# A change to a kernel

A Trainium2 kernel in Tile. Each change is traced through the code before it is run; then its result is given, and at the end why.

## The inputs

From the reference program:

~~~python
D_MODEL = 1024
BATCH = 1
SEQ = 512
DEPTH = 2
CHUNK = 64
N_B_LAYERS = DEPTH // 2
N_A_LAYERS = DEPTH - N_B_LAYERS
SSM_EXPAND = 2
SSM_D_INNER = SSM_EXPAND * D_MODEL
SSM_HEAD_DIM = 64
SSM_HEADS = SSM_D_INNER // SSM_HEAD_DIM
SSM_GROUPS = 8
SSM_HEADS_PER_GROUP = SSM_HEADS // SSM_GROUPS
SSM_STATE = 128
SSM_CONV = 4
SSM_CONV_DIM = SSM_D_INNER + 2 * SSM_GROUPS * SSM_STATE
SSM_IN_DIM = 2 * SSM_D_INNER + 2 * SSM_GROUPS * SSM_STATE + SSM_HEADS
SSD_CHUNK = CHUNK
DT_MIN = 0.001
DT_MAX = 0.1
DIFF_HEAD_DIM = 64
DIFF_V_DIM = 2 * DIFF_HEAD_DIM
DIFF_HEADS = D_MODEL // DIFF_V_DIM
DIFF_WIDTH = DIFF_HEADS * DIFF_V_DIM
KV_DIM = DIFF_HEADS * 2 * DIFF_HEAD_DIM + DIFF_WIDTH
Q_BLOCK = 128
ALIBI_MAX_EXP = 8.0
EPS = 1e-5
kernel_name = "yoco_mamba2_diffattn_alibi_trunk"
_drawn_inputs = setup_inputs
def setup_inputs(seed: int = 0) -> dict:
    key = jax.random.key(seed)
    ks = jax.random.split(key, 18)
    f32 = jnp.float32
    def nrm(k, shape, scale):
        return jax.random.normal(k, shape, f32) * scale
    def gain(k, shape):
        return 1.0 + 0.05 * jax.random.normal(k, shape, f32)
    x = jax.random.normal(ks[0], (BATCH, SEQ, D_MODEL), f32)
    a_norm_g = gain(ks[1], (N_A_LAYERS, D_MODEL))
    a_w_in = nrm(ks[2], (N_A_LAYERS, D_MODEL, SSM_IN_DIM), D_MODEL ** -0.5)
    a_conv_w = nrm(ks[3], (N_A_LAYERS, SSM_CONV, SSM_CONV_DIM), SSM_CONV ** -0.5)
    a_conv_b = nrm(ks[4], (N_A_LAYERS, SSM_CONV_DIM), 0.01)
    u = jax.random.uniform(ks[5], (N_A_LAYERS, SSM_HEADS), f32)
    dt0 = jnp.exp(u * (math.log(DT_MAX) - math.log(DT_MIN)) + math.log(DT_MIN))
    a_dt_bias = dt0 + jnp.log(-jnp.expm1(-dt0))
    a_a_log = jnp.log(jax.random.uniform(ks[6], (N_A_LAYERS, SSM_HEADS), f32, 1.0, 16.0))
    a_d_skip = gain(ks[7], (N_A_LAYERS, SSM_HEADS))
    a_gate_norm_g = gain(ks[8], (N_A_LAYERS, SSM_D_INNER))
    a_w_out = nrm(ks[9], (N_A_LAYERS, SSM_D_INNER, D_MODEL), SSM_D_INNER ** -0.5)
    kv_norm_g = gain(ks[10], (D_MODEL,))
    w_kv = nrm(ks[11], (D_MODEL, KV_DIM), D_MODEL ** -0.5)
    b_norm_g = gain(ks[12], (N_B_LAYERS, D_MODEL))
    b_w_in = nrm(ks[13], (N_B_LAYERS, D_MODEL, 2 * DIFF_WIDTH), D_MODEL ** -0.5)
    b_lambda = nrm(ks[14], (N_B_LAYERS, 4, DIFF_HEAD_DIM), 0.1)
    b_sub_g = gain(ks[15], (N_B_LAYERS, DIFF_V_DIM))
    b_w_out = nrm(ks[16], (N_B_LAYERS, DIFF_WIDTH, D_MODEL), DIFF_WIDTH ** -0.5)
    final_norm_g = gain(ks[17], (D_MODEL,))
    return {"x": x, "a_norm_g": a_norm_g, "a_w_in": a_w_in, "a_conv_w": a_conv_w,
            "a_conv_b": a_conv_b, "a_dt_bias": a_dt_bias, "a_a_log": a_a_log,
            "a_d_skip": a_d_skip, "a_gate_norm_g": a_gate_norm_g, "a_w_out": a_w_out,
            "kv_norm_g": kv_norm_g, "w_kv": w_kv, "b_norm_g": b_norm_g, "b_w_in": b_w_in,
            "b_lambda": b_lambda, "b_sub_g": b_sub_g, "b_w_out": b_w_out,
            "final_norm_g": final_norm_g}
def setup_inputs(seed=0):
    import zlib
    import numpy as np
    out = dict(_drawn_inputs(seed))
    spreads = {}
    factors = {'a_conv_b': 5.005, 'kv_norm_g': 3.068, 'b_norm_g': 3.04, 'b_sub_g': 4.391}
    for name, (base, spread) in spreads.items():
        noise = np.random.default_rng([zlib.crc32(name.encode()), seed]).standard_normal(out[name].shape)
        drawn = base * np.exp(spread * noise) if base else spread * noise
        out[name] = __import__('jax').numpy.asarray(drawn.astype(out[name].dtype))
    for name, factor in factors.items():
        out[name] = (out[name] * factor).astype(out[name].dtype)
    return out
~~~

## The kernel

This version passes the check below.

~~~python
import math
from contextlib import ExitStack
import concourse.bass as bass
import concourse.tile as tile
from concourse import mybir
from concourse.masks import make_identity
from concourse._compat import with_exitstack
F32 = mybir.dt.float32
F32R = mybir.dt.float32r
I32 = mybir.dt.int32
AF = mybir.ActivationFunctionType
ALU = mybir.AluOpType
AX = mybir.AxisListType
PSUM = bass.MemoryType.PSUM
P = 128
S = 512
D = 1024
NT = S // P
KD = D // P
G = 8
R = 4
HD = 64
H = 32
NQ = 4
DH = 8
EPS = 1e-5
LAM0 = 0.8 - 0.6 * math.exp(-0.3)
BIG = 1e30
ROOT2 = (1024.0 / 27.0) ** 2
ORDER_B = "v0 k0k1 q0t0 q1t1 k2k3 q2t2 v1 q3t3 k4k5 q4t4 v2 q5t5 k6k7 q6t6 b0 v3 q7t7 b1 c2 c3".split()
C_CW, C_CB, C_GA, C_GK, C_GB, C_GG, C_SG, C_DTB, C_AL = 0, 128, 160, 168, 176, 184, 200, 201, 202
N_PAR = 203
class Ordered:
    def __init__(self, tc, engine):
        self.tc, self.engine, self.on = tc, engine, False
    def __getattr__(self, name):
        op = getattr(self.engine, name)
        def call(*args, **kw):
            i = op(*args, **kw)
            if self.on:
                self.tc.keep_in_program_order(i)
            return i
        return call
@with_exitstack
def trunk(ctx, tc, x, x_t, par, w_dt, w_in, w_out, w_kvqg, w_bo, d_skip, lam_qk, fin_g, out):
    nc = tc.nc
    V, A, T = (Ordered(tc, e) for e in (nc.vector, nc.scalar, nc.tensor))
    GP = nc.gpsimd
    const = ctx.enter_context(tc.tile_pool(name="const", bufs=1))
    res = ctx.enter_context(tc.tile_pool(name="res", bufs=1))
    wp = ctx.enter_context(tc.tile_pool(name="wp", bufs=2))
    small = ctx.enter_context(tc.tile_pool(name="small", bufs=2))
    psum = ctx.enter_context(tc.tile_pool(name="psum", bufs=1, space=PSUM))
    def mm_bank(name):
        return psum.tile([P, 512], F32, tag="mm", name=name, bufs=4)
    turns = [0, 1]
    def ss_bank(name):
        turns[0] += 1
        tag = "mm" if turns[0] % turns[1] >= 3 else "ss"
        return psum.tile([P, 512], F32, tag=tag, name=name, bufs=3 if tag == "ss" else 4)
    def long_bank(name):
        return psum.tile([P, 512], F32, tag="long", name=name)
    order_a = "z0 g0 g1 z1 g2 g3 z2 g4 o0 g5 z3 g6 g7 o1 o2 o3".split()
    segs = []
    for it in order_a + ORDER_B:
        segs += [(it[0], int(it[1]) if len(it) == 2 else it, k) for k in range(2 if it[0] in "zgo" else 1)]
    prm = const.tile([P, N_PAR], F32, name="prm")
    nc.scalar.dma_start(prm[:], par)
    x_tok = res.tile([P, NT, D], F32, name="x_tok")
    ident = const.tile([P, P], F32, name="ident")
    make_identity(nc, ident)
    sg1 = const.tile([P, 1], F32, name="sg1")
    def source(seg):
        kind, a, b = seg
        if kind == "z":
            return w_in[a * 6 + b], [prm[:, C_GA + 4 * b + i:C_GA + 4 * b + i + 1] for i in range(4)]
        if kind == "g":
            return w_in[(a // 2) * 6 + 2 + (a % 2) * 2 + b], [prm[:, C_GA + 4 * b + i:C_GA + 4 * b + i + 1] for i in range(4)]
        if kind == "o":
            return w_out[a * 2 + b], [prm[:, C_GG + 4 * a + i:C_GG + 4 * a + i + 1] for i in range(4)]
        if kind in "bc":
            return w_bo[a], None
        name = f"v{a}" if kind == "v" else a
        at = C_GK if kind in "vk" else C_GB
        return w_kvqg[[i for i in ORDER_B if i[0] not in "bc"].index(name)], [prm[:, at + i:at + i + 1] for i in range(8)]
    ready = {}
    fetched = [0]
    def load(i):
        seg = segs[i]
        src, gains = source(seg)
        nk = 8 if seg[0] in "vkqt" else 4
        w = 2048 // nk
        raw = wp.tile([P, nk, w], F32, tag="raw", name=f"raw{i}", bufs=2)
        fetched[0] += 1
        def split():
            pool, tags = (bp, ("dec", "dec")) if seg == ("o", 3, 1) else (wp, ("whi", "wlo"))
            hi, lo = (pool.tile([P, nk, w], F32R, tag=tag, name=f"{n}{i}", bufs=2) for n, tag in zip(("whi", "wlo"), tags))
            ready[seg] = (hi, lo)
            def head(k):
                if gains:
                    A.activation(hi[:, k, :], raw[:, k, :], AF.Copy, scale=gains[k])
                else:
                    A.copy(hi[:, k, :], raw[:, k, :])
            def rest(k):
                if gains:
                    V.scalar_tensor_tensor(out=lo[:, k, :], in0=raw[:, k, :], scalar=gains[k],
                                           in1=hi[:, k, :].bitcast(F32), op0=ALU.mult, op1=ALU.subtract)
                else:
                    V.tensor_tensor(out=lo[:, k, :], in0=raw[:, k, :], in1=hi[:, k, :].bitcast(F32), op=ALU.subtract)
            return [(head, rest, k) for k in range(nk)]
        if i == 0:
            for k in range(nk):
                load_x(k)
                nc.sync.dma_start(raw[:, k, :], src[:, k * w:(k + 1) * w])
        else:
            nc.sync.dma_start(raw.rearrange("p k n -> p (k n)"), src)
        return split
    def lay(piece):
        head, rest, k = piece[:3]
        head(k)
        rest(k)
    def fetch(upto):
        while fetched[0] < min(upto, len(segs)):
            for piece in load(fetched[0])():
                lay(piece)
    def use(seg):
        fetch(segs.index(seg) + 3)
        return ready.pop(seg)
    loaded = {}
    pieces = []
    clock = [0]
    put_off = []
    def later(n, fn):
        put_off.append((clock[0] + n, fn))
    def flush():
        while put_off:
            put_off.sort(key=lambda e: e[0])
            put_off.pop(0)[1]()
    def use_b(seg, first=None, pace=None):
        i = segs.index(seg)
        while pieces:
            lay(pieces.pop(0))
        if i + 2 < len(segs) and fetched[0] == i + 2:
            loaded[i + 2] = load(i + 2)
        if seg == ("o", 3, 0):
            for piece in loaded.pop(i + 2)():
                lay(piece)
        if i + 1 in loaded:
            new = loaded.pop(i + 1)()
            pace = pace or 32 // len(new)
            pieces.extend(p + (pace if k else first or pace,) for k, p in enumerate(new))
        return ready.pop(seg)
    def paced(gen):
        at = 0
        for n in gen:
            at += n
            clock[0] += n
            put_off.sort(key=lambda e: e[0])
            while put_off and put_off[0][0] <= clock[0]:
                put_off.pop(0)[1]()
            if pieces and at >= pieces[0][3]:
                lay(pieces.pop(0))
                at = 0
            yield n
    def mm3(ps, lhs, rhs, first, last):
        (lh, ll), (rh, rl) = lhs, rhs
        T.matmul(ps, lhsT=lh, rhs=rh, start=first, stop=False)
        T.matmul(ps, lhsT=lh, rhs=rl, start=False, stop=False)
        T.matmul(ps, lhsT=ll, rhs=rh, start=False, stop=last)
    def rsqrt(v, n, tag, bufs=2):
        y = small.tile([P, n], F32, tag=f"{tag}_y", name=f"{tag}_y", bufs=bufs)
        c = small.tile([P, n], F32, tag=f"{tag}_c", name=f"{tag}_c", bufs=bufs)
        iy = small.tile([P, n], I32, tag=f"{tag}_i", name=f"{tag}_i", bufs=bufs)
        def vyy():
            if n == 1:
                V.scalar_tensor_tensor(out=c, in0=y, scalar=v, in1=y, op0=ALU.mult, op1=ALU.mult)
            else:
                V.tensor_tensor(out=c, in0=y, in1=v, op=ALU.mult)
                V.tensor_tensor(out=c, in0=c, in1=y, op=ALU.mult)
        V.tensor_scalar(out=iy, in0=v.bitcast(I32), scalar1=1, scalar2=None, op0=ALU.logical_shift_right)
        V.tensor_scalar(out=y.bitcast(I32), in0=iy, scalar1=-1.0, scalar2=float(0x5F3759DF - 2 ** 31), op0=ALU.mult, op1=ALU.add)
        vyy()
        V.scalar_tensor_tensor(out=c, in0=c, scalar=-10.0 / 3.0, in1=c, op0=ALU.add, op1=ALU.mult)
        V.scalar_tensor_tensor(out=y, in0=c, scalar=5.0, in1=y, op0=ALU.add, op1=ALU.mult)
        vyy()
        V.scalar_tensor_tensor(out=y, in0=c, scalar=-64.0 / 3.0, in1=y, op0=ALU.add, op1=ALU.mult)
        return y
    def root1(ss, vb, k, tag):
        s, y, c, nv = (small.tile([P, 1], F32, tag=f"{tag}_{i}", name=f"{tag}_{i}", bufs=2) for i in "sycn")
        A.activation(s, ss, AF.Sqrt, scale=k, bias=vb)
        def rest():
            V.tensor_scalar(out=nv, in0=ss, scalar1=-k, scalar2=vb, op0=ALU.mult, op1=ALU.subtract)
            V.reciprocal(y, s)
            V.tensor_scalar(out=c, in0=y, scalar1=nv, scalar2=y, op0=ALU.mult, op1=ALU.mult)
            V.tensor_scalar(out=y, in0=c, scalar1=3.0, scalar2=y, op0=ALU.add, op1=ALU.mult)
            return y
        return rest
    def run(gen):
        for _ in gen:
            pass
    done = set()
    dense = [None]
    def fill(n):
        for _ in range(n):
            next(dense[0], None)
    def until(key):
        while key not in done:
            next(dense[0], None)
    def squares(ss, t, sq=None):
        if sq is None:
            sq = small.tile([P, D], F32, tag="wide", name=f"sq{t}", bufs=2)
        A.activation(sq, x_tok[:, t, :], AF.Square, accum_out=ss[:, t:t + 1])
    def scales(tag, ss):
        V.tensor_scalar(out=ss, in0=ss, scalar1=ROOT2 / D, scalar2=ROOT2 * EPS, op0=ALU.mult, op1=ALU.add)
        col = res.tile([P, NT], F32, tag="r_col", name=f"{tag}r_col")
        V.tensor_copy(col, rsqrt(ss, NT, "y"))
        w = small.tile([P, NT + 1, P], F32, tag="wide", name=f"{tag}diag", bufs=2)
        GP.memset(w[:, NT], 1.0)
        for t in range(NT):
            GP.tensor_tensor(out=w[:, t], in0=ident, in1=col[:, t:t + 1].to_broadcast([P, P]), op=ALU.mult)
        ps = long_bank(f"{tag}ps_r")
        T.matmul(ps, lhsT=w[:, NT], rhs=w[:, 0:NT].rearrange("p t n -> p (t n)"), start=True, stop=True)
        row = res.tile([P, S], F32, tag="r_row", name=f"{tag}r_row")
        A.copy(row, ps)
        return col, row
    def turn_rows(tag, t, xn, hh, hl):
        for b in range(2):
            ps = ss_bank(f"{tag}tp{t}_{b}")
            for i in range(4):
                k = 4 * b + i
                T.transpose(ps[:, i * P:(i + 1) * P], xn[:, k * P:(k + 1) * P], ident)
            psv = ps.rearrange("p (k n) -> p k n", n=P)
            oh = hh[:, 4 * b:4 * b + 4, t * P:(t + 1) * P]
            A.copy(oh, psv)
            later(2, lambda b=b, psv=psv, oh=oh: V.tensor_tensor(out=hl[:, 4 * b:4 * b + 4, t * P:(t + 1) * P], in0=psv,
                                                                 in1=oh.bitcast(F32), op=ALU.subtract))
    def new_h(tag):
        return [res.tile([P, KD, S], F32R, tag=f"hT_{i}", name=f"{tag}_{i}") for i in ("hi", "lo")]
    def tok_mm(ps, t, b, w):
        tk = slice(t * P, (t + 1) * P)
        for k in range(4):
            kk = 4 * b + k
            mm3(ps, (hh[:, kk, tk], hl[:, kk, tk]), (w[0][:, k, :], w[1][:, k, :]), b == 0 and k == 0, b == 1 and k == 3)
            yield
    hh, hl = new_h("a")
    sctx = ExitStack()
    sm = sctx.enter_context(tc.tile_pool(name="setup", bufs=1))
    bctx = ExitStack()
    bp = bctx.enter_context(tc.tile_pool(name="bp", bufs=1))
    bp2 = bctx.enter_context(tc.tile_pool(name="bp2", bufs=2))
    zt = {}
    yT = {}
    conv_out = {}
    def z_out(j, t, ps):
        zs = bp2.tile([P, 512], F32, tag="zs", name=f"zs{j}_{t}", bufs=6)
        A.activation(zs, ps, AF.Silu, scale=r_col[:, t:t + 1])
        zt[j, t] = zs
    warm = ss_bank("warm")
    for i in range(24):
        T.transpose(warm[:, 0:P], ident, ident)
    xt = [bp2.tile([P, 2, S], F32, tag="yl", name=f"xt{i}", bufs=4) for i in range(4)]
    def load_x(k):
        nc.sync.dma_start(xt[k // 2][:, k % 2, :], x_t[:, k, :])
    def split_x(k):
        A.copy(hh[:, k, :], xt[k // 2][:, k % 2, :])
        V.tensor_tensor(out=hl[:, k, :], in0=xt[k // 2][:, k % 2, :], in1=hh[:, k, :].bitcast(F32), op=ALU.subtract)
    first = load(0)()
    wh, wl = ready.pop(("z", 0, 0))
    for k in range(4, KD):
        load_x(k)
    pz0 = [mm_bank(f"pz0_{t}") for t in range(NT)]
    V.on = A.on = True
    for k in range(4):
        split_x(k)
        lay(first[k])
    V.on = A.on = False
    for k in range(4):
        for t in range(NT):
            tk = slice(t * P, (t + 1) * P)
            mm3(pz0[t], (hh[:, k, tk], hl[:, k, tk]), (wh[:, k, :], wl[:, k, :]), k == 0, False)
    for k in range(4, KD):
        split_x(k)
    fetch(2)
    for t in range(NT):
        nc.sync.dma_start(x_tok[:, t, :], x[t * P:(t + 1) * P, :])
    ss = sm.tile([P, NT], F32, name="ass")
    for t in range(NT):
        squares(ss, t)
    r_col, r_row = scales("a", ss)
    V.tensor_scalar(out=sg1, in0=prm[:, C_SG:C_SG + 1], scalar1=0.5 * (1.0 - LAM0), scalar2=None, op0=ALU.mult)
    dtw_raw = sm.tile([P, KD, H], F32, name="dtw_raw")
    nc.sync.dma_start(dtw_raw[:], w_dt)
    dwh = bp2.tile([P, KD, NQ, H], F32R, tag="yh", name="dwh", bufs=4)
    dwl = bp2.tile([P, KD, NQ, H], F32R, tag="yl", name="dwl", bufs=4)
    for k in range(KD):
        src = dtw_raw[:, k, :].unsqueeze(1).to_broadcast([P, NQ, H])
        gk = prm[:, C_GA + k:C_GA + k + 1]
        A.activation(dwh[:, k], src, AF.Copy, scale=gk)
        V.scalar_tensor_tensor(out=dwl[:, k], in0=src, scalar=gk, in1=dwh[:, k].bitcast(F32), op0=ALU.mult, op1=ALU.subtract)
    ps_dt = ss_bank("ps_dt")
    for k in range(KD):
        mm3(ps_dt, (dwh[:, k].rearrange("p c h -> p (c h)"), dwl[:, k].rearrange("p c h -> p (c h)")),
            (hh[:, k, :], hl[:, k, :]), k == 0, k == KD - 1)
    pre = sm.tile([P, P], F32, name="pre")
    for c in range(NQ):
        sl = slice(c * H, (c + 1) * H)
        V.tensor_tensor(out=pre[sl, :], in0=ps_dt[sl, c * P:(c + 1) * P], in1=r_row[sl, c * P:(c + 1) * P], op=ALU.mult)
    V.tensor_scalar(out=pre, in0=pre, scalar1=prm[:, C_DTB:C_DTB + 1], scalar2=None, op0=ALU.add)
    e1 = sm.tile([P, P], F32, name="e1")
    A.activation(e1, pre, AF.Abs)
    A.activation(e1, e1, AF.Exp, scale=-1.0)
    q1 = sm.tile([P, P], F32, name="q1")
    V.tensor_scalar(out=q1, in0=e1, scalar1=2.0, scalar2=None, op0=ALU.add)
    V.reciprocal(q1, q1)
    V.tensor_tensor(out=q1, in0=q1, in1=e1, op=ALU.mult)
    q2 = sm.tile([P, P], F32, name="q2")
    V.tensor_tensor(out=q2, in0=q1, in1=q1, op=ALU.mult)
    pl = sm.tile([P, P], F32, name="pl")
    V.tensor_scalar(out=pl, in0=q2, scalar1=2.0 / 17.0, scalar2=None, op0=ALU.mult)
    for m in (15, 13, 11, 9, 7, 5, 3):
        V.scalar_tensor_tensor(out=pl, in0=pl, scalar=2.0 / m, in1=q2, op0=ALU.add, op1=ALU.mult)
    V.scalar_tensor_tensor(out=pl, in0=pl, scalar=2.0, in1=q1, op0=ALU.add, op1=ALU.mult)
    dtp = sm.tile([P, P], F32, name="dtp")
    V.scalar_tensor_tensor(out=dtp, in0=pre, scalar=0.0, in1=pl, op0=ALU.max, op1=ALU.add)
    ea = sm.tile([P, 1], F32, name="ea")
    A.activation(ea, prm[:, C_AL:C_AL + 1], AF.Exp)
    adt = sm.tile([P, P], F32, name="adt")
    V.tensor_scalar(out=adt, in0=dtp, scalar1=ea, scalar2=-1.0, op0=ALU.mult, op1=ALU.mult)
    ones = sm.tile([P, P], F32, name="ones")
    GP.memset(ones, 1.0)
    acs = sm.tile([P, P], F32, name="acs")
    V.tensor_tensor_scan(out=acs, data0=ones, data1=adt, initial=0.0, op0=ALU.mult, op1=ALU.add)
    acs_d = tc.dram_tile([H, NQ, P], F32, name="acs_d")
    for c in range(NQ):
        nc.sync.dma_start(acs_d[:, c, :], acs[c * H:(c + 1) * H, :])
    toe = sm.tile([P, P], F32, name="toe")
    A.activation(toe, acs, AF.Exp, scale=-1.0, bias=acs[:, P - 1:P])
    dsk = const.tile([P, H], F32, name="dsk")
    nc.scalar.dma_start(dsk[:], d_skip.partition_broadcast(P))
    w0 = use(("z", 0, 1))
    for t in range(NT):
        run(tok_mm(pz0[t], t, 1, w0))
        z_out(0, t, pz0[t])
    ps_tt = ss_bank("ps_tt")
    for i, src in enumerate((dtp, acs, toe)):
        T.transpose(ps_tt[:, i * P:(i + 1) * P], src, ident)
    tok = const.tile([P, 4, NQ, H], F32, name="tok")
    V.tensor_copy(tok[:, 0:3].rearrange("p a c h -> p (a c h)"), ps_tt[:, 0:3 * P])
    A.activation(tok[:, 3], tok[:, 1], AF.Exp)
    dt_tok, acs_tok, toe_tok, eacs_tok = (tok[:, i] for i in range(4))
    def z_proj(j):
        pz = [mm_bank(f"pz{j}_{t}") for t in range(NT)]
        for b in range(2):
            w = use(("z", j, b))
            for t in range(NT):
                yield from tok_mm(pz[t], t, b, w)
                if b:
                    z_out(j, t, pz[t])
    def conv(ps, ft, name, bufs):
        xc = bp2.tile([P, S], F32, tag=f"xc_{name}", name=f"xc{ft}", bufs=bufs)
        cw = [prm[:, C_CW + 4 * ft + k:C_CW + 4 * ft + k + 1] for k in range(4)]
        u = small.tile([P, S], F32, tag="wide", name=f"u{ft}", bufs=2)
        V.tensor_tensor(out=u, in0=ps, in1=r_row, op=ALU.mult)
        A.activation(xc, u, AF.Identity, scale=cw[3], bias=prm[:, C_CB + ft:C_CB + ft + 1])
        for k in (2, 1, 0):
            d = 3 - k
            V.scalar_tensor_tensor(out=xc[:, d:], in0=u[:, :S - d], scalar=cw[k], in1=xc[:, d:], op0=ALU.mult, op1=ALU.add)
        A.activation(xc, xc, AF.Silu)
        return xc
    def group_proj(g):
        pg = [mm_bank(f"pg{g}_{i}") for i in range(4)]
        fts = [(16 + g, "b", 1), (24 + g, "c", 2), (2 * g, "x0", 1), (2 * g + 1, "x1", 1)]
        outs = []
        for b in range(2):
            wh, wl = use(("g", g, b))
            for i in range(4):
                cs = slice(i * P, (i + 1) * P)
                for k in range(4):
                    kk = 4 * b + k
                    mm3(pg[i], (wh[:, k, cs], wl[:, k, cs]), (hh[:, kk, :], hl[:, kk, :]),
                        b == 0 and k == 0, b == 1 and k == 3)
                    yield
                if b:
                    outs.append(conv(pg[i], *fts[i]))
        conv_out[g] = outs
    def out_mm(po, j, t, w):
        tk = slice(t * P, (t + 1) * P)
        for k in range(4):
            yh, yl = yT[2 * j + k // 2]
            mm3(po, (yh[:, k % 2, tk], yl[:, k % 2, tk]), (w[0][:, k, :], w[1][:, k, :]), k == 0, k == 3)
            yield
    def out_proj(j):
        for n in range(2 if j < 3 else 1):
            w = (use if j < 3 else use_b)(("o", j, n))
            ns = slice(n * 512, (n + 1) * 512)
            for t in range(NT):
                po = mm_bank(f"po{j}_{n}_{t}")
                yield from out_mm(po, j, t, w)
                V.tensor_tensor(out=x_tok[:, t, ns], in0=po, in1=x_tok[:, t, ns], op=ALU.add)
                if j == 3:
                    sq = small.tile([P, S], F32, tag="wide", name=f"sq3_{t}", bufs=2)
                    A.activation(sq, x_tok[:, t, ns], AF.Square, accum_out=bss[:, 0, t:t + 1])
    def stream_a():
        for it in order_a[1:]:
            j = int(it[1])
            yield from {"z": z_proj, "g": group_proj, "o": out_proj}[it[0]](j)
            done.add(it)
        while True:
            yield
    bss = small.tile([P, 2, NT], F32, name="bss", bufs=1)
    decs = {}
    def decays(j):
        for g in (2 * j, 2 * j + 1):
            hs = slice(R * g, R * g + R)
            dec = bp.tile([P, R, NQ, P], F32, tag="dec", name=f"dec{g}", bufs=2)
            nc.sync.dma_start(dec.rearrange("p h c l -> p (h c l)"),
                                acs_d[hs].rearrange("h c l -> (h c l)").partition_broadcast(P))
            een = small.tile([P, R, 2], F32, tag="een", name=f"een{g}")
            GP.tensor_copy(een, dec[:, :, 1:3, P - 1])
            for h in range(R):
                GP.tensor_tensor(out=dec[:, h], in0=dec[:, h], in1=acs_tok[:, :, R * g + h].unsqueeze(2).to_broadcast([P, NQ, P]), op=ALU.subtract)
                GP.affine_select(out=dec[:, h], in_=dec[:, h], compare_op=ALU.is_ge, fill=-BIG, base=0,
                                 pattern=[[0, NQ], [1, P]], channel_multiplier=-1)
            decs[g] = (dec, een)
        for g in (2 * j, 2 * j + 1):
            dec, een = decs[g]
            A.activation(een, een, AF.Exp)
            for h in range(0, R, 2):
                A.activation(dec[:, h:h + 2], dec[:, h:h + 2], AF.Exp)
    def ssd(g):
        bc, cc, x0, x1 = conv_out.pop(g)
        xc = (x0, x1)
        dec, een = decs.pop(g)
        hs = slice(R * g, R * g + R)
        pcb = long_bank(f"pcb{g}")
        for c in range(NQ):
            cs = slice(c * P, (c + 1) * P)
            T.matmul(pcb[:, cs], lhsT=bc[:, cs], rhs=cc[:, cs], start=True, stop=True)
        pbt = ss_bank(f"pbt{g}")
        for c in range(3):
            T.transpose(pbt[:, c * P:(c + 1) * P], bc[:, c * P:(c + 1) * P], ident)
        bt = bp.tile([P, 3, P], F32, tag="bt", name=f"bt{g}")
        A.copy(bt.rearrange("p c n -> p (c n)"), pbt[:, 0:3 * P])
        xdt = bp.tile([P, NQ, R, HD], F32, tag="xdt", name=f"xdt{g}")
        dx = bp.tile([P, NQ, R, HD], F32, tag="dx", name=f"dx{g}")
        for j in range(2):
            pxt = ss_bank(f"pxt{g}_{j}")
            for c in range(NQ):
                T.transpose(pxt[:, c * P:(c + 1) * P], xc[j][:, c * P:(c + 1) * P], ident)
            pv = pxt.rearrange("p (c h e) -> p c h e", h=2, e=HD)
            h2 = slice(R * g + 2 * j, R * g + 2 * j + 2)
            V.tensor_tensor(out=xdt[:, :, 2 * j:2 * j + 2, :], in0=pv, in1=dt_tok[:, :, h2].unsqueeze(3).to_broadcast([P, NQ, 2, HD]), op=ALU.mult)
            V.tensor_tensor(out=dx[:, :, 2 * j:2 * j + 2, :], in0=pv,
                            in1=dsk[:, h2].unsqueeze(1).unsqueeze(3).to_broadcast([P, NQ, 2, HD]), op=ALU.mult)
        xe = bp.tile([P, 3, R, HD], F32, tag="xe", name=f"xe{g}")
        for c in range(3):
            GP.tensor_tensor(out=xe[:, c], in0=xdt[:, c], in1=toe_tok[:, c, hs].unsqueeze(2).to_broadcast([P, R, HD]), op=ALU.mult)
        for h in range(R):
            V.tensor_tensor(out=dec[:, h], in0=dec[:, h], in1=pcb.rearrange("p (c l) -> p c l", l=P), op=ALU.mult)
        hst = bp.tile([P, 3, R, HD], F32, tag="hst", name=f"hst{g}")
        hsf = hst.rearrange("p c h e -> p c (h e)")
        psA = ss_bank(f"psA{g}")
        for c in range(2):
            T.matmul(psA[:, c * 256:(c + 1) * 256], lhsT=bt[:, c, :], rhs=xe[:, c].rearrange("p h e -> p (h e)"), start=True, stop=True)
        A.copy(hsf[:, 0], psA[:, 0:256])
        GP.tensor_tensor(out=hst[:, 1], in0=hst[:, 0], in1=een[:, :, 0:1].to_broadcast([P, R, HD]), op=ALU.mult)
        V.tensor_tensor(out=hsf[:, 1], in0=psA[:, 256:512], in1=hsf[:, 1], op=ALU.add)
        psB = ss_bank(f"psB{g}")
        T.matmul(psB[:, 0:256], lhsT=bt[:, 2, :], rhs=xe[:, 2].rearrange("p h e -> p (h e)"), start=True, stop=True)
        GP.tensor_tensor(out=hst[:, 2], in0=hst[:, 1], in1=een[:, :, 1:2].to_broadcast([P, R, HD]), op=ALU.mult)
        V.tensor_tensor(out=hsf[:, 2], in0=psB[:, 0:256], in1=hsf[:, 2], op=ALU.add)
        ss4 = small.tile([P, NQ], F32, tag="ss4", name=f"ss4{g}")
        tmp = bp.tile([P, NQ, R, HD], F32, tag="tmp", name=f"tmp{g}")
        pyd = []
        for q in range(2):
            pyd.append(ss_bank(f"pyd{g}_{q}"))
            for c in (2 * q, 2 * q + 1):
                for h in range(R):
                    o = (c % 2) * 256 + h * HD
                    T.matmul(pyd[q][:, o:o + HD], lhsT=dec[:, h, c, :], rhs=xdt[:, c, h, :], start=True, stop=True)
            dq = dx[:, 2 * q:2 * q + 2].rearrange("p c h e -> p c (h e)")
            V.tensor_tensor(out=dq, in0=pyd[q].rearrange("p (c e) -> p c e", c=2), in1=dq, op=ALU.add)
        if g % 2 and g < G - 1:
            decays((g + 1) // 2)
        po1 = ss_bank(f"po1{g}")
        T.matmul(po1[:, 256:512], lhsT=cc[:, P:2 * P], rhs=hsf[:, 0], start=True, stop=True)
        po2 = ss_bank(f"po2{g}")
        for c in (2, 3):
            T.matmul(po2[:, (c - 2) * 256:(c - 1) * 256], lhsT=cc[:, c * P:(c + 1) * P], rhs=hsf[:, c - 1], start=True, stop=True)
        V.tensor_tensor(out=tmp[:, 1], in0=po1[:, 256:512].rearrange("p (h e) -> p h e", e=HD),
                        in1=eacs_tok[:, 1, hs].unsqueeze(2).to_broadcast([P, R, HD]), op=ALU.mult)
        V.tensor_tensor(out=tmp[:, 2:4], in0=po2.rearrange("p (c h e) -> p c h e", h=R, e=HD),
                        in1=eacs_tok[:, 2:4, hs].unsqueeze(3).to_broadcast([P, 2, R, HD]), op=ALU.mult)
        zo = (g % 2) * 256
        u = dx.rearrange("p c h e -> p c (h e)")
        tm = tmp.rearrange("p c h e -> p c (h e)")
        for c in range(NQ):
            if c:
                GP.tensor_tensor(out=u[:, c], in0=u[:, c], in1=tm[:, c], op=ALU.add)
            V.tensor_tensor(out=u[:, c], in0=u[:, c], in1=zt[g // 2, c][:, zo:zo + 256], op=ALU.mult)
            A.activation(tm[:, c], u[:, c], AF.Square, accum_out=ss4[:, c:c + 1])
        v4 = small.tile([P, NQ], F32, tag="v4", name=f"v4{g}")
        V.tensor_scalar(out=v4, in0=ss4, scalar1=ROOT2 / 256.0, scalar2=ROOT2 * EPS, op0=ALU.mult, op1=ALU.add)
        r4 = rsqrt(v4, NQ, "y")
        for c in range(NQ):
            A.activation(tm[:, c], u[:, c], AF.Copy, scale=r4[:, c:c + 1])
        yh = bp2.tile([P, 2, S], F32R, tag="yh", name=f"yh{g}", bufs=4)
        yl = bp2.tile([P, 2, S], F32R, tag="yl", name=f"yl{g}", bufs=4)
        for j in range(2):
            pyt = ss_bank(f"pyt{g}_{j}")
            for c in range(NQ):
                T.transpose(pyt[:, c * P:(c + 1) * P], tm[:, c, j * P:(j + 1) * P], ident)
            A.copy(yh[:, j, :], pyt)
            V.tensor_tensor(out=yl[:, j, :], in0=pyt, in1=yh[:, j, :].bitcast(F32), op=ALU.subtract)
        yT[g] = (yh, yl)
    decays(0)
    dense[0] = stream_a()
    for g in range(G):
        until(f"g{g}")
        ssd(g)
    until("o3")
    hh, hl = new_h("b")
    done.clear()
    xn = {}
    def row_norm(t, po):
        y = x_tok[:, t, 512:D]
        def square():
            xn[t] = small.tile([P, D], F32, tag="wide", name=f"xn{t}", bufs=2)
            A.activation(xn[t][:, 512:D], y, AF.Square, accum_out=bss[:, 1, t:t + 1])
            rest = root1(bss[:, 1, t:t + 1], bss[:, 0, t:t + 1], 4.0 / D, "b")
            later(3, lambda: root(rest))
        def root(rest):
            r = rest()
            later(2, lambda: A.activation(xn[t], x_tok[:, t], AF.Copy, scale=r))
        later(1, lambda: V.tensor_tensor(out=y, in0=po, in1=y, op=ALU.add))
        later(3, square)
    def last_rows():
        w = use_b(("o", 3, 1), pace=2)
        for t in range(NT):
            po = mm_bank(f"po3_1_{t}")
            for _ in out_mm(po, 3, t, w):
                yield 2
            row_norm(t, po)
    due = [0.0]
    def beside(n):
        due[0] += n
        while due[0] > 0:
            due[0] -= next(dense[0], due[0])
    T.on = V.on = A.on = True
    later(9, lambda: V.tensor_scalar(out=bss[:, 0], in0=bss[:, 0], scalar1=4.0 / D, scalar2=4.0 * EPS, op0=ALU.mult, op1=ALU.add))
    dense[0] = paced(last_rows())
    beside(24)
    turn_rows("b", 0, xn[0], hh, hl)
    run(dense[0])
    turn_rows("b", 1, xn[1], hh, hl)
    bctx.close()
    sctx.close()
    turns[:] = [0, 4]
    cp = ctx.enter_context(tc.tile_pool(name="cp", bufs=1))
    cp2 = ctx.enter_context(tc.tile_pool(name="cp2", bufs=2))
    v_sb = cp.tile([P, NT, D], F32, name="v_sb")
    def v_proj(n):
        wh, wl = use_b(("v", n, 0), *((18, 2) if n == 0 else ()))
        cs = slice(n * 256, (n + 1) * 256)
        for t in range(NT):
            pv = mm_bank(f"pv{n}_{t}")
            tk = slice(t * P, (t + 1) * P)
            for k in range(KD):
                mm3(pv[:, 0:256], (hh[:, k, tk], hl[:, k, tk]), (wh[:, k, :], wl[:, k, :]), k == 0, k == KD - 1)
                yield 1
            A.copy(v_sb[:, t, cs], pv[:, 0:256])
    q_lo = [cp.tile([P, 2, S], F32R, name=f"q_lo{i}") for i in range(2)]
    kT, qT, gT, oT = {}, {}, {}, {}
    def feat_proj(pair):
        wh, wl = use_b((pair[0], pair, 0))
        for i in range(2):
            kind, h = pair[2 * i], int(pair[2 * i + 1])
            pf = mm_bank(f"p{kind}{h}")
            cs = slice(i * P, (i + 1) * P)
            for k in range(KD):
                mm3(pf, (wh[:, k, cs], wl[:, k, cs]), (hh[:, k, :], hl[:, k, :]), k == 0, k == KD - 1)
                yield 2
            if kind == "t":
                th = small.tile([P, S], F32, tag="wide", name=f"th{h}", bufs=2)
                A.activation(th, pf, AF.Tanh, scale=0.5)
                gt = cp2.tile([P, S], F32, tag="gt", name=f"gt{h}", bufs=3)
                V.scalar_tensor_tensor(out=gt, in0=th, scalar=1.0, in1=pf, op0=ALU.add, op1=ALU.mult)
                gT[h] = gt
            else:
                two = cp2.tile([P, 2, S], F32R, tag=f"{kind}2", name=f"{kind}2_{h}", bufs=4 if kind == "k" else 2)
                for m in range(2):
                    own, far = slice(64 * m, 64 * m + 64), slice(64 - 64 * m, 128 - 64 * m)
                    A.copy(two[own, m, :], pf[own, :])
                    if kind == "q":
                        A.copy(two[far, m, :], pf[own, :])
                    V.tensor_tensor(out=two[far, m, :] if kind == "k" else q_lo[h % 2][own, m, :], in0=pf[own, :],
                                    in1=two[own, m, :].bitcast(F32), op=ALU.subtract)
                (kT if kind == "k" else qT)[h] = two
            done.add(f"{kind}{h}")
    def bo_mm(pb, w, h, t, n):
        oh, ol = oT[h]
        tk = slice(t * P, (t + 1) * P)
        k = h % 2
        mm3(pb, (oh[:, tk], ol[:, tk]), (w[0][:, 2 * k + n, :], w[1][:, 2 * k + n, :]), k == 0, k == 1)
    def b_out(p):
        w = use_b(("b", p, 0))
        for t in range(NT):
            for n in range(2):
                ns = slice(n * 512, (n + 1) * 512)
                pb = mm_bank(f"pb{p}_{t}_{n}")
                for k in range(2):
                    bo_mm(pb, w, 2 * p + k, t, n)
                    yield 2
                V.tensor_tensor(out=x_tok[:, t, ns], in0=pb, in1=x_tok[:, t, ns], op=ALU.add)
    def stream_b():
        for it in ORDER_B:
            if it[0] == "c":
                yield from rows()
                return
            yield from b_out(int(it[1])) if it[0] == "b" else v_proj(int(it[1])) if it[0] == "v" else feat_proj(it)
            done.add(it)
    st = {}
    def scores(h, t):
        if t == 0:
            bias = cp2.tile([P, S], F32, tag="bias", name=f"bias{h}")
            V.tensor_scalar(out=bias, in0=dist, scalar1=-(2.0 ** (2 - h)), scalar2=None, op0=ALU.mult)
            st[h] = (bias, small.tile([P, 2, NT], F32, tag="mx", name=f"mx{h}"),
                     small.tile([P, 2, NT], F32, tag="sums", name=f"sums{h}"), [],
                     small.tile([P, NT], F32, tag="ratio", name=f"ratio{h}"), long_bank(f"po{h}"), [],
                     cp2.tile([P, NT, P], F32, tag="on", name=f"on{h}", bufs=2),
                     small.tile([P, NT], F32, tag="o_ss", name=f"o_ss{h}"))
        bias, mx, sums, s = st[h][0:4]
        k2, q2, ql = kT[h], qT[h], q_lo[h % 2]
        n = (t + 1) * P
        tq = slice(t * P, (t + 1) * P)
        s.append([cp2.tile([P, S], F32, tag=f"s{i}", name=f"s{h}_{t}_{i}", bufs=2) for i in range(2)])
        for i in range(2):
            ps = ss_bank(f"sc{h}_{t}_{i}")
            T.matmul(ps[:, :n], lhsT=q2[:, i, tq], rhs=k2[:, i, :n], start=True, stop=False)
            T.matmul(ps[:, :n], lhsT=ql[:, i, tq], rhs=k2[:, i, :n], start=False, stop=True)
            so = s[t][i][:, :n]
            V.tensor_tensor_reduce(out=so, in0=ps[:, :n], in1=bias[:, S - n:], scale=-0.125, scalar=3e38,
                                   op0=ALU.add, op1=ALU.min, accum_out=mx[:, i, t:t + 1])
            A.activation(so, so, AF.Exp, scale=-1.0, bias=mx[:, i, t:t + 1], accum_out=sums[:, i, t:t + 1])
    def turn(h, t):
        sums, s, c, po, wT = st[h][2:7]
        n = (t + 1) * P
        ct = c[:, t:t + 1]
        V.reciprocal(ct, sums[:, 1, t:t + 1])
        V.scalar_tensor_tensor(out=ct, in0=ct, scalar=nlam, in1=sums[:, 0, t:t + 1], op0=ALU.mult, op1=ALU.mult)
        w = s[t][0][:, :n]
        V.scalar_tensor_tensor(out=w, in0=s[t][1][:, :n], scalar=ct, in1=w, op0=ALU.mult, op1=ALU.add)
        pt = ss_bank(f"pt{h}_{t}")
        for b in range(t + 1):
            T.transpose(pt[:, b * P:(b + 1) * P], w[:, b * P:(b + 1) * P], ident)
        wT.append(cp2.tile([P, S], F32, tag="wT", name=f"wT{h}_{t}"))
        A.copy(wT[t][:, :n], pt[:, :n])
    def values(h, t):
        po, wT, on, ss = st[h][5:9]
        for b in range(t + 1):
            T.matmul(po[:, t * P:(t + 1) * P], lhsT=wT[t][:, b * P:(b + 1) * P], rhs=v_sb[:, b, h * P:(h + 1) * P], start=b == 0, stop=b == t)
        A.copy(on[:, t], po[:, t * P:(t + 1) * P])
        sq = cp2.tile([P, P], F32, tag="sq", name=f"sq{h}_{t}")
        A.activation(sq, on[:, t], AF.Square, accum_out=ss[:, t:t + 1])
    def norm_tile(h, t, beside_root=lambda: None):
        sums = st[h][2]
        po, wT, on, ss = st[h][5:9]
        vb = small.tile([P, 1], F32, tag="vb", name=f"vb{h}_{t}", bufs=2)
        V.tensor_scalar(out=vb, in0=sums[:, 0, t:t + 1], scalar1=4.0 * EPS, scalar2=sums[:, 0, t:t + 1], op0=ALU.mult, op1=ALU.mult)
        rest = root1(ss[:, t:t + 1], vb, 4.0 / P, "o1")
        beside_root()
        r = rest()
        A.activation(on[:, t], on[:, t], AF.Copy, scale=r)
    def norm_head(h, a=0, b=NT):
        sums = st[h][2]
        po, wT, on, ss = st[h][5:9]
        tag = "o" if b - a == NT else f"o{b - a}_"
        v = small.tile([P, b - a], F32, tag=f"{tag}_v", name=f"o_v{h}_{a}", bufs=2 if b - a == NT else 1)
        V.scalar_tensor_tensor(out=v, in0=sums[:, 0, a:b], scalar=ROOT2 * EPS, in1=sums[:, 0, a:b], op0=ALU.mult, op1=ALU.mult)
        V.scalar_tensor_tensor(out=v, in0=ss[:, a:b], scalar=ROOT2 / P, in1=v, op0=ALU.mult, op1=ALU.add)
        r = rsqrt(v, b - a, tag, 2 if b - a == NT else 1)
        V.tensor_tensor(out=on[:, a:b], in0=on[:, a:b], in1=r.unsqueeze(2).to_broadcast([P, b - a, P]), op=ALU.mult)
    def gate_head(h, a=0, b=NT):
        on = st[h][7]
        pt = ss_bank(f"pot{h}_{a}")
        cs = slice(a * P, b * P)
        for t in range(a, b):
            T.transpose(pt[:, t * P:(t + 1) * P], on[:, t, :], ident)
        if a == 0:
            oT[h] = [cp2.tile([P, S], F32R, tag=f"o{i}", name=f"o{i}{h}", bufs=4) for i in "hl"]
        oh, ol = oT[h]
        og = pt if b - a < NT else cp2.tile([P, S], F32, tag="og", name=f"og{h}_{a}", bufs=1)
        V.scalar_tensor_tensor(out=og[:, cs], in0=pt[:, cs], scalar=sg1[:, 0:1], in1=gT[h][:, cs], op0=ALU.mult, op1=ALU.mult)
        A.copy(oh[:, cs], og[:, cs])
        V.tensor_tensor(out=ol[:, cs], in0=og[:, cs], in1=oh[:, cs].bitcast(F32), op=ALU.subtract)
    dense[0] = paced(stream_b())
    due[0] = 0.0
    beside(8)
    turn_rows("b", 2, xn[2], hh, hl)
    beside(8)
    turn_rows("b", 3, xn[3], hh, hl)
    beside(16)
    flush()
    disti = cp2.tile([P, S], I32, tag="og", name="disti", bufs=1)
    GP.iota(disti, pattern=[[-1, S]], base=S - P, channel_multiplier=1)
    dist = cp.tile([P, S], F32, name="dist")
    V.tensor_copy(dist, disti)
    A.activation(dist, dist, AF.Abs)
    GP.memset(dist[0:64, S - 64:S], BIG)
    for i in range(2):
        for m in range(2):
            GP.memset(q_lo[i][64 - 64 * m:128 - 64 * m, m, :].bitcast(F32), 0.0)
    lq = cp2.tile([P, 4, 64], F32, tag="gt", name="lq", bufs=3)
    nc.sync.dma_start(lq.rearrange("p a d -> p (a d)"), lam_qk.rearrange("a d -> (a d)").partition_broadcast(P))
    lqv = lq.rearrange("p (a b) d -> p a b d", b=2)
    lp = lqv[:, :, 0]
    V.tensor_tensor(out=lp, in0=lqv[:, :, 0], in1=lqv[:, :, 1], op=ALU.mult)
    ls = small.tile([P, 2], F32, name="ls", bufs=1)
    V.reduce_sum(ls, lp, axis=AX.X)
    A.activation(ls, ls, AF.Exp)
    nlam = small.tile([P, 1], F32, name="nlam", bufs=1)
    V.scalar_tensor_tensor(out=nlam, in0=ls[:, 1:2], scalar=-LAM0, in1=ls[:, 0:1], op0=ALU.add, op1=ALU.subtract)
    V.on = A.on = False
    ot = []
    fss = small.tile([P, NT, 2], F32, tag="f_ss", name="fss", bufs=1)
    def rows():
        ws = {0: use_b(("c", 2, 0), 1, 2)}
        pb = {}
        for t, n, hs in ((0, 0, (4, 5)), (1, 0, (4, 5)), (0, 1, (4, 5)), (1, 1, (4, 5)),
                         (2, 0, (4, 5)), (0, 0, (6,)), (1, 0, (6,)), (0, 1, (6,)), (1, 1, (6,)), (2, 0, (6,)),
                         (0, 0, (7,)), (0, 1, (7,)), (1, 0, (7,)), (1, 1, (7,)),
                         (2, 1, (4, 5, 6)), (3, 0, (4, 5, 6)), (2, 0, (7,)), (2, 1, (7,)),
                         (3, 1, (4, 5, 6)), (3, 0, (7,)), (3, 1, (7,))):
            if n not in ws:
                ws[n] = use_b(("c", 3, 0))
            if (t, n) not in pb:
                pb[t, n] = (ss_bank if (t, n) == (2, 0) else mm_bank)(f"pc{t}_{n}")
            tk = slice(t * P, (t + 1) * P)
            for h in hs:
                oh, ol = oT[h]
                mm3(pb[t, n], (oh[:, tk], ol[:, tk]), (ws[n][0][:, h - 4, :], ws[n][1][:, h - 4, :]), h == 4, h == 7)
                yield 2
            if hs == (7,):
                add(t, n, pb[t, n])
    def half(t, n):
        hs = slice(n * 512, (n + 1) * 512)
        return x_tok[:, t, hs], fg[:, hs], ot[t][:, hs], out[t * P:(t + 1) * P, hs]
    def add(t, n, ps):
        y, f, o, dst = half(t, n)
        V.tensor_tensor(out=y, in0=ps, in1=y, op=ALU.add)
        A.activation(ps, y, AF.Square, accum_out=fss[:, t, n:n + 1])
    def last_root(t):
        vb = small.tile([P, 1], F32, tag="vb", name=f"fvb{t}", bufs=2)
        V.tensor_scalar(out=vb, in0=fss[:, t, 0:1], scalar1=4.0 / D, scalar2=4.0 * EPS, op0=ALU.mult, op1=ALU.add)
        return root1(fss[:, t, 1:2], vb, 4.0 / D, "f")
    def scale(t, n, r):
        y, f, o, dst = half(t, n)
        A.activation(o, y, AF.Copy, scale=r)
        GP.tensor_tensor(out=o, in0=o, in1=f, op=ALU.mult)
        nc.sync.dma_start(dst, o)
    def scale_v(t, n, r):
        y, f, o, dst = half(t, n)
        V.scalar_tensor_tensor(out=o, in0=y, scalar=r, in1=f, op0=ALU.mult, op1=ALU.mult)
        nc.sync.dma_start(dst, o)
    until("q0t0")
    due[0] = 0.0
    last = None
    for h in range(DH):
        for t in range(NT):
            share = (13.0, 15.3, 17.6, 19.35)[t]
            if (h, t) == (DH - 1, 2):
                break
            scores(h, t)
            beside(share / 3)
            if h > 1 and t == 0:
                gate_head(h - 2)
            if last:
                turn(*last)
            beside(share * 2 / 3)
            if last:
                values(*last)
                if t == 0:
                    norm_head(h - 1)
            last = h, t
    h = DH - 1
    turns[:] = [0, 1]
    fg = res.tile([P, D], F32, tag="hT_lo", name="fg")
    nc.sync.dma_start(fg[:], fin_g.partition_broadcast(P))
    scores(h, 2)
    beside(6)
    gate_head(h - 1)
    turn(h, 1)
    beside(4)
    values(h, 1)
    norm_head(h, 0, 2)
    beside(7.6)
    scores(h, 3)
    ot += [cp2.tile([P, D], F32, tag="k2", name=f"ot{t}", bufs=4) for t in range(NT)]
    beside(2)
    gate_head(h, 0, 2)
    turn(h, 2)
    idle = small.tile([P, 1], F32, name="idle", bufs=1)
    A.on = True
    A.activation(idle, st[h][2][:, 0, 0:1], AF.Sqrt)
    A.on = False
    beside(6)
    values(h, 2)
    norm_tile(h, 2)
    beside(7.4)
    A.on = True
    turn(h, 3)
    beside(4)
    gate_head(h, 2, 3)
    r0 = last_root(0)()
    scale(0, 0, r0)
    scale(0, 1, r0)
    rest1 = last_root(1)
    values(h, 3)
    r1 = rest1()
    norm_tile(h, 3, lambda: scale(1, 0, r1))
    scale(1, 1, r1)
    beside(12)
    V.on = True
    rest2 = last_root(2)
    gate_head(h, 3, 4)
    r2 = rest2()
    scale_v(2, 0, r2)
    scale_v(2, 1, r2)
    run(dense[0])
    rest3 = last_root(3)
    y, f, o, dst = half(3, 0)
    V.tensor_tensor(out=o, in0=y, in1=f, op=ALU.mult)
    r3 = rest3()
    A.activation(o, o, AF.Copy, scale=r3)
    nc.sync.dma_start(dst, o)
    scale_v(3, 1, r3)
def kernel(x, a_norm_g, a_w_in, a_conv_w, a_conv_b, a_dt_bias, a_a_log, a_d_skip, a_gate_norm_g,
           a_w_out, kv_norm_g, w_kv, b_norm_g, b_w_in, b_lambda, b_sub_g, b_w_out, final_norm_g):
    import numpy as np
    import concourse.bacc as bacc
    from concourse.bass_utils import run_bass_kernel_spmd
    def rows(v):
        return np.asarray(v).reshape(-1, P).T
    def blocks(w, kt=4, cols=512):
        w = np.asarray(w)
        k, n = w.shape
        return w.reshape(k // (kt * P), kt, P, n // cols, cols).transpose(3, 0, 2, 1, 4).reshape(-1, P, kt * cols)
    def pairs(w):
        return w.reshape(-1, 2, P, 1024).transpose(0, 2, 1, 3).reshape(-1, P, 2048)
    wo = np.asarray(a_w_out)[0]
    w = np.asarray(a_w_in)[0]
    zw, xw, bw, cw, dw = np.split(w, [2048, 4096, 5120, 6144], axis=1)
    parts = []
    for j in range(4):
        parts.append(zw[:, 512 * j:512 * j + 512])
        for g in (2 * j, 2 * j + 1):
            parts += [bw[:, P * g:P * g + P], cw[:, P * g:P * g + P], xw[:, 256 * g:256 * g + 256]]
    conv = np.asarray(a_conv_w)[0].reshape(4, 32, P).transpose(2, 1, 0).reshape(P, 128)
    par = np.concatenate([
        conv, rows(np.asarray(a_conv_b)[0]), rows(np.asarray(a_norm_g)[0]), rows(kv_norm_g), rows(np.asarray(b_norm_g)[0]),
        rows(np.asarray(a_gate_norm_g)[0]), rows(np.asarray(b_sub_g)[0]),
        np.tile(np.asarray(a_dt_bias)[0], 4)[:, None], np.tile(np.asarray(a_a_log)[0], 4)[:, None],
    ], axis=1)
    kv, qg = np.asarray(w_kv), np.asarray(b_w_in)[0]
    cols = {
        "k": lambda h: kv[:, P * h:P * h + P],
        "v": lambda j: kv[:, D + 256 * j:D + 256 * j + 256],
        "q": lambda h: qg[:, P * h:P * h + P],
        "t": lambda h: qg[:, D + P * h:D + P * h + P],
    }
    arrays = {
        "x": np.asarray(x)[0],
        "x_t": np.asarray(x)[0].T.reshape(KD, P, S).transpose(1, 0, 2),
        "par": par,
        "w_dt": dw.reshape(KD, P, H).transpose(1, 0, 2),
        "w_in": blocks(np.concatenate(parts, axis=1)),
        "w_out": np.concatenate([blocks(wo[512 * j:512 * j + 512]) for j in range(4)]),
        "w_kvqg": np.concatenate([blocks(np.concatenate([cols[it[i]](int(it[i + 1])) for i in range(0, len(it), 2)], axis=1), 8, 256)
                                  for it in ORDER_B if it[0] not in "bc"]),
        "w_bo": np.concatenate([pairs(np.asarray(b_w_out)[0, :512]), blocks(np.asarray(b_w_out)[0, 512:])]),
        "d_skip": np.asarray(a_d_skip)[0],
        "lam_qk": np.asarray(b_lambda)[0],
        "fin_g": np.asarray(final_norm_g),
    }
    arrays = {f"in_{k}": np.ascontiguousarray(v) for k, v in arrays.items()}
    nc = bacc.Bacc("TRN2", target_bir_lowering=False, num_devices=1)
    args = [nc.dram_tensor(k, v.shape, mybir.dt.from_np(v.dtype), kind="ExternalInput").ap() for k, v in arrays.items()]
    o = nc.dram_tensor("out", (S, D), F32, kind="ExternalOutput").ap()
    with tile.TileContext(nc, schedule_with_timeline_sim=True) as tc:
        trunk(tc, *args, o)
    r = run_bass_kernel_spmd(nc, [arrays], core_ids=[0])
    return r.results[0]["out"].reshape(1, S, D)
~~~

## The check

Each version is built for the chip and then run in the instruction-level simulator with its race detector on. The run must end, and the outputs must be finite and agree with the reference within bounds. A version can fail by a data race, a semaphore race, a deadlock, NaN or inf, wrong values, a read of memory that it has not written, or a refusal by the build. The simulator fills memory that was never written with NaN and refuses most reads of bytes that still belong to an earlier tile. Tile gives a tile its slot at its first write; tiles of one tag take their slots in the order in which the code first writes them, while other ready work may be reordered; a deadlock over slots is found when the kernel is built.

## Change 1, to the kernel above

~~~diff
--- before.py
+++ after.py
@@ -359,7 +359,7 @@
     def conv(ps, ft, name, bufs):
         xc = bp2.tile([P, S], F32, tag=f"xc_{name}", name=f"xc{ft}", bufs=bufs)
         cw = [prm[:, C_CW + 4 * ft + k:C_CW + 4 * ft + k + 1] for k in range(4)]
-        u = small.tile([P, S], F32, tag="wide", name=f"u{ft}", bufs=2)
+        u = ps
         V.tensor_tensor(out=u, in0=ps, in1=r_row, op=ALU.mult)
         A.activation(xc, u, AF.Identity, scale=cw[3], bias=prm[:, C_CB + ft:C_CB + ft + 1])
         for k in (2, 1, 0):
@@ -662,14 +662,14 @@
         A.copy(on[:, t], po[:, t * P:(t + 1) * P])
         sq = cp2.tile([P, P], F32, tag="sq", name=f"sq{h}_{t}")
         A.activation(sq, on[:, t], AF.Square, accum_out=ss[:, t:t + 1])
-    def norm_tile(h, t, beside_root=lambda: None):
+    def norm_eps(h, t):
         sums = st[h][2]
-        po, wT, on, ss = st[h][5:9]
         vb = small.tile([P, 1], F32, tag="vb", name=f"vb{h}_{t}", bufs=2)
         V.tensor_scalar(out=vb, in0=sums[:, 0, t:t + 1], scalar1=4.0 * EPS, scalar2=sums[:, 0, t:t + 1], op0=ALU.mult, op1=ALU.mult)
-        rest = root1(ss[:, t:t + 1], vb, 4.0 / P, "o1")
-        beside_root()
-        r = rest()
+        return vb
+    def norm_tile(h, t):
+        on, ss = st[h][7:9]
+        r = root1(ss[:, t:t + 1], norm_eps(h, t), 4.0 / P, "o1")()
         A.activation(on[:, t], on[:, t], AF.Copy, scale=r)
     def norm_head(h, a=0, b=NT):
         sums = st[h][2]
@@ -680,7 +680,7 @@
         V.scalar_tensor_tensor(out=v, in0=ss[:, a:b], scalar=ROOT2 / P, in1=v, op0=ALU.mult, op1=ALU.add)
         r = rsqrt(v, b - a, tag, 2 if b - a == NT else 1)
         V.tensor_tensor(out=on[:, a:b], in0=on[:, a:b], in1=r.unsqueeze(2).to_broadcast([P, b - a, P]), op=ALU.mult)
-    def gate_head(h, a=0, b=NT):
+    def gate_head(h, a=0, b=NT, between=lambda: None):
         on = st[h][7]
         pt = ss_bank(f"pot{h}_{a}")
         cs = slice(a * P, b * P)
@@ -692,6 +692,7 @@
         og = pt if b - a < NT else cp2.tile([P, S], F32, tag="og", name=f"og{h}_{a}", bufs=1)
         V.scalar_tensor_tensor(out=og[:, cs], in0=pt[:, cs], scalar=sg1[:, 0:1], in1=gT[h][:, cs], op0=ALU.mult, op1=ALU.mult)
         A.copy(oh[:, cs], og[:, cs])
+        between()
         V.tensor_tensor(out=ol[:, cs], in0=og[:, cs], in1=oh[:, cs].bitcast(F32), op=ALU.subtract)
     dense[0] = paced(stream_b())
     due[0] = 0.0
@@ -723,13 +724,13 @@
     V.on = A.on = False
     ot = []
     fss = small.tile([P, NT, 2], F32, tag="f_ss", name="fss", bufs=1)
+    pb = {}
     def rows():
         ws = {0: use_b(("c", 2, 0), 1, 2)}
-        pb = {}
         for t, n, hs in ((0, 0, (4, 5)), (1, 0, (4, 5)), (0, 1, (4, 5)), (1, 1, (4, 5)),
                          (2, 0, (4, 5)), (0, 0, (6,)), (1, 0, (6,)), (0, 1, (6,)), (1, 1, (6,)), (2, 0, (6,)),
                          (0, 0, (7,)), (0, 1, (7,)), (1, 0, (7,)), (1, 1, (7,)),
-                         (2, 1, (4, 5, 6)), (3, 0, (4, 5, 6)), (2, 0, (7,)), (2, 1, (7,)),
+                         (2, 1, (4, 5, 6)), (2, 0, (7,)), (2, 1, (7,)), (3, 0, (4, 5, 6)),
                          (3, 1, (4, 5, 6)), (3, 0, (7,)), (3, 1, (7,))):
             if n not in ws:
                 ws[n] = use_b(("c", 3, 0))
@@ -740,15 +741,15 @@
                 oh, ol = oT[h]
                 mm3(pb[t, n], (oh[:, tk], ol[:, tk]), (ws[n][0][:, h - 4, :], ws[n][1][:, h - 4, :]), h == 4, h == 7)
                 yield 2
-            if hs == (7,):
-                add(t, n, pb[t, n])
+            if hs == (7,) and t < 2:
+                add(t, n)
     def half(t, n):
         hs = slice(n * 512, (n + 1) * 512)
         return x_tok[:, t, hs], fg[:, hs], ot[t][:, hs], out[t * P:(t + 1) * P, hs]
-    def add(t, n, ps):
+    def add(t, n):
         y, f, o, dst = half(t, n)
-        V.tensor_tensor(out=y, in0=ps, in1=y, op=ALU.add)
-        A.activation(ps, y, AF.Square, accum_out=fss[:, t, n:n + 1])
+        V.tensor_tensor(out=y, in0=pb[t, n], in1=y, op=ALU.add)
+        A.activation(pb[t, n], y, AF.Square, accum_out=fss[:, t, n:n + 1])
     def last_root(t):
         vb = small.tile([P, 1], F32, tag="vb", name=f"fvb{t}", bufs=2)
         V.tensor_scalar(out=vb, in0=fss[:, t, 0:1], scalar1=4.0 / D, scalar2=4.0 * EPS, op0=ALU.mult, op1=ALU.add)
@@ -807,26 +808,33 @@
     values(h, 2)
     norm_tile(h, 2)
     beside(7.4)
-    A.on = True
+    A.on = V.on = True
     turn(h, 3)
     beside(4)
     gate_head(h, 2, 3)
-    r0 = last_root(0)()
+    rest0 = last_root(0)
+    vb = norm_eps(h, 3)
+    values(h, 3)
+    r0 = rest0()
+    rest = root1(st[h][8][:, 3:4], vb, 4.0 / P, "o1")
     scale(0, 0, r0)
+    rest1 = last_root(1)
+    A.activation(st[h][7][:, 3], st[h][7][:, 3], AF.Copy, scale=rest())
     scale(0, 1, r0)
-    rest1 = last_root(1)
-    values(h, 3)
+    beside(6)
+    add(2, 0)
     r1 = rest1()
-    norm_tile(h, 3, lambda: scale(1, 0, r1))
+    beside(6)
+    gate_head(h, 3, 4, between=lambda: add(2, 1))
+    rest2 = last_root(2)
+    scale(1, 0, r1)
     scale(1, 1, r1)
-    beside(12)
-    V.on = True
-    rest2 = last_root(2)
-    gate_head(h, 3, 4)
     r2 = rest2()
     scale_v(2, 0, r2)
+    run(dense[0])
+    add(3, 0)
+    add(3, 1)
     scale_v(2, 1, r2)
-    run(dense[0])
     rest3 = last_root(3)
     y, f, o, dst = half(3, 0)
     V.tensor_tensor(out=o, in0=y, in1=f, op=ALU.mult)
~~~

### Trace

1. Hunks in order.
 - `conv`: `u` becomes the PSUM tile `ps` (tag "mm") instead of an SBUF "wide" tile.
 - `norm_tile`: split into `norm_eps` (tag "vb") and a shorter `norm_tile`.
 - `gate_head`: gains a `between` hook before the `ol` subtraction.
 - `rows`: `pb` moves outside; (2,0,(7,)) and (2,1,(7,)) now come before (3,0,(4,5,6)); `add` runs inside only for t < 2.
 - `add`: takes its bank from `pb`.
 - Tail: `V.on` is set earlier; `values(h, 3)`, the roots, the scales and adds (2,0), (2,1), (3,0), (3,1) are re-sequenced; `beside(12)` becomes two `beside(6)`.

2. `conv`. `V.tensor_tensor(out=u, in0=ps, in1=r_row, op=ALU.mult)` now reads and writes the same PSUM elements at equal offsets, in fp32. The Trainium skill's PSUM page allows VectorE 4-byte writes and at most one tensor input from PSUM; `r_row` is in SBUF. Later, `in0=u[:, :S - d]` is in PSUM and `in1=xc[:, d:]` in SBUF: again one PSUM input. ScalarE may read PSUM. `u` is written in full before it is read, since `ps` is 512 wide and S = 512. Does holding the bank longer close a cycle? Every reader of pg{g}_{i} is emitted inside `conv`, before the next `mm_bank` first write of another projection, and four tiles fill four slots. That closes it.

3. "vb", "o1" and "f" tags, two slots each. The vb tiles in order are vb7_2, fvb0, vb7_3, fvb1, fvb2, fvb3. fvb1 needs fvb0 free: `r0 = rest0()`, its last reader, is emitted before `rest1 = last_root(1)`. fvb2 needs vb7_3 free: `rest()` is called before it. f_y of row 0 is last read by `scale(0, 1, r0)`, before `r2 = rest2()` writes the third f_y. f_y of row 1 is last read by `scale(1, 1, r1)`, before `rest3`. No cycle, even with V and A in program order.

4. PSUM slots at the tail. Tag "mm": pc0_0, pc1_0, pc0_1, pc1_1 fill four slots and are released by the adds inside `rows`; pc2_1, pc3_0 and pc3_1 follow. Three tiles in four slots do not need one another's release. Tag "ss": pc2_0 holds one of three until `add(2, 0)`. The other ss tiles meanwhile (sc7_3_*, pot7_0, pt7_2, pt7_3, pot7_2) each have their readers emitted within their own function, so two slots suffice. This closes too.

5. The order of `rows` against the main line needs a count. Does each group with head 7 still follow the `gate_head` that writes its columns? `beside(n)` adds n to `due[0]` and draws from the stream while it is positive, so the cost drawn is the first stream position at or above the sum asked.

6. Start of the count. `until("q0t0")` ends when `done.add(it)` runs, and that same `next` goes on to the first yield of q1t1, worth 2. Then `due[0] = 0.0`. Remaining before `rows`: q1t1 has 30 left; k2k3, q2t2, v1, q3t3, k4k5, q4t4, v2, q5t5, k6k7, q6t6, b0, v3, q7t7, b1 are 14 items of 32 (v: 4·8·1; pair: 2·8·2; b: 4·2·2·2). 30 + 448 = 478.

7. Positions inside the new `rows`, in cost after 478. Five groups (4,5) end at 20. Five groups (6,) end at 30. (0,0), (0,1), (1,0), (1,1) with 7 end at 38. (2,1,(4,5,6)) gives 40, 42, 44. Then (2,0,(7,)) is 46, (2,1,(7,)) is 48, (3,0,(4,5,6)) ends at 54, (3,1,(4,5,6)) at 60, (3,0,(7,)) is 62 and (3,1,(7,)) is 64.

8. Sum asked by the main line. Per head 13 + 15.3 + 17.6 + 19.35 = 65.25; seven heads make 456.75. Head 7, t = 0 and 1, adds 28.3: 485.05. In rows units (minus 478) that is 7.05, drawn 8. Then:
 - `beside(6)`: 13.05, drawn 14; then `gate_head(6)`.
 - `beside(4)`: 17.05, drawn 18.
 - `beside(7.6)`: 24.65, drawn 26. Head 6 starts at 22, after its gate.
 - `beside(2)`: 26.65, drawn 28; then `gate_head(h, 0, 2)`. Head 7 for t = 0 starts at 32, after it.
 - `beside(6)`: 32.65, drawn 34.
 - `beside(7.4)`: 40.05, drawn 42.
 - `turn(h, 3)`, then `beside(4)`: 44.05.

9. The last of these by hand. `due[0]` is 40.05 − 42 = −1.95 before; plus 4 is 2.05. One draw (position 44, (2,1) head 6) leaves 0.05, still positive, so a further draw follows: position 46. In the new list that is (2,0,(7,)), whose `mm3` reads `oh[:, tk]` and `ol[:, tk]` with `tk` = 256:384 from `oT[7]`.

10. Who wrote those columns? `gate_head(h, 0, 2)` wrote `cs` = 0:256 of oh7 and ol7. Columns 256:384 are written by `gate_head(h, 2, 3)`, and the code has `turn(h, 3)`, `beside(4)`, `gate_head(h, 2, 3)` in that order. So the three matmuls are emitted one call before the write. Tile orders accesses by the traced order: the later write waits for the read, not the reverse. T.on is also True.

11. Is the old list consistent with this count? There position 46 was (3,0) with head 4, and (2,0,(7,)) sat at 52, after `gate_head(h, 2, 3)`. Old `beside(12)` reached 56.05, drawn 58, below the first (3,·,(7,)) at 62. The count agrees with a correct old version. A margin of 0.05 is above float rounding, as the sums are of a few hundred.

12. What do the bytes hold? Tags "oh" and "ol" have `bufs=4`, and heads 0 to 7 make eight tiles each, so oh7 sits in a slot that an earlier head used (head 3, by rotation). Columns 256:384 were fully written by that earlier tile and not yet by oh7. The check refuses most reads of bytes still belonging to an earlier tile.

13. Remaining places. `beside(6)` after the gate asks 50.05, drawn 52, so `add(2, 0)` follows its group at 46; the next reaches 56.05, drawn 58, so (2,1) at 48 is complete for `add(2, 1)`, and head 7 of row 3 (62) is drawn only in `run(dense[0])`, after `gate_head(h, 3, 4)`. `add(3, 0)` and `add(3, 1)` follow that run. These close.

14. Weighing. Slots, operand legality and the other new accesses close. The read of oh7 and ol7 columns 256:384 before their write is fixed by emission order, so it occurs on every schedule. Were it not refused, output rows 256 to 383 would be wrong, but the refusal of the read is met first. The forecast is a read of another tile's data.

Verdict before the run: it reads memory that it has not written, or goes out of bounds (chance of passing: 4 in 100).

### Result

The version read memory that it had not written, or went out of bounds.

~~~text
RuntimeError: Attempt to read data for sbuf tensor oh7_6627 (id: 665) accessed memory that's potentially conflicting with
  - oh3_5755 (line 690, id: 556)
~~~

## Trying a fix

Steps 9, 10 and 12 found it: position 46 is drawn one call before `gate_head(h, 2, 3)`. The message's `oh7_6627` is the tile whose columns 256:384 that group reads, and `oh3_5755`, first written four heads earlier, is the slot's previous owner. The repair must stop that draw at position 44.

~~~diff
--- before.py
+++ after.py
@@ -811,5 +811,5 @@
     A.on = V.on = True
     turn(h, 3)
-    beside(4)
+    beside(3)
     gate_head(h, 2, 3)
     rest0 = last_root(0)
~~~

The sum asked becomes 43.05, so the draw ends at 44, below the group at 46, with 0.95 to spare. The two `beside(6)` calls then reach 49.05 and 55.05, drawn 50 and 56: groups 46 and 48 precede `add(2, 0)` and `add(2, 1)`, and 62 still waits for `run(dense[0])`. The new row order stays and no tile is added. The remaining risk is a fault in the re-sequenced tail that the refused read hid. Chance of passing: 90 in 100.

The patched version passed the check.

The pass confirms that ending the draw at 44 lets `gate_head(h, 2, 3)` write its columns before the group at 46 reads them; the patched version was not run on a chip. It cures the fault and keeps the reordered list. Stopping the draw at 44 is one repair and not the only one: calling `gate_head(h, 2, 3)` ahead of that draw would also put the write before the read. It gives up the (2, 0, (7,)) draw before that gate and asks 1 less in total before `run(dense[0])`. No hunk was tested alone.

## Why change 1 failed

The deciding rule is that program order sets which data a read sees: Tile holds a later write back behind an earlier read, and never holds that read back for the later write.

In the passing kernel the same `beside(4)` was safe because (3, 0, (4, 5, 6)) stood ahead: the second draw was its head 4, and (2, 0, (7,)) came three draws later. A chip would multiply head 3's stale gated values into token tile 2 and give wrong rows (not run).

The trace in hindsight. Steps 9 and 10 decided it, on the counts of steps 6 to 8, which hold when recounted. Step 12's rotation to head 3 is what the message prints. The patched version bears out the remainder: asking 3 instead of 4 turns 2.05 into 1.05, one draw instead of two, and the read no longer precedes its write. It also settles, for the simulator, the slot and operand doubts of steps 2 to 4, since it keeps those lines.

To carry over. When a hand-paced generator's work list is reordered or its pace is changed, recount the draws up to each producer call on the main line, remainder included, and check that no consumer of a column range moves ahead of the call that writes that range.
